# GpSimd weight split and rotary combine issued as column halves

A Trainium2 kernel in raw Bass, reviewed for correctness before it was run.

## The reference

~~~python
import jax, jax.numpy as jnp
from jax import lax
import numpy as np
import math
D_MODEL = 1024
BATCH = 1
SEQ = 1024
DEPTH = 1
HEAD_DIM = 64
A_HEADS = 8
B_HEADS = 8
IDX_HEADS = 8
IDX_DIM = 64
DILATED_PATTERNS = ((128, 1), (512, 4), (2048, 16))
TOPK_MAX = 256
D_A = A_HEADS * HEAD_DIM
D_B = B_HEADS * HEAD_DIM
D_FF = ((8 * D_MODEL + 767) // 768) * 256
ROPE_THETA = 10000.0
RMS_EPS = 1e-6
BLOCK = 128
ATTN_SCALE = HEAD_DIM ** -0.5
IDX_SCALE = (IDX_DIM ** -0.5) * (IDX_HEADS ** -0.5)
IN_SPLITS = (D_A, D_A, D_A, D_B, HEAD_DIM, HEAD_DIM, IDX_HEADS * IDX_DIM, IDX_DIM, IDX_HEADS, D_MODEL, D_MODEL)
IN_OFFSETS = tuple(int(o) for o in np.cumsum(IN_SPLITS)[:-1])
D_IN = int(sum(IN_SPLITS))
def rmsnorm(x, g):
    x32 = x.astype(jnp.float32)
    y = x32 * lax.rsqrt(jnp.mean(x32 * x32, axis=-1, keepdims=True) + RMS_EPS)
    return (y * g.astype(jnp.float32)).astype(x.dtype)
def rope(z, pos):
    half = z.shape[-1] // 2
    inv_freq = ROPE_THETA ** (-jnp.arange(half, dtype=jnp.float32) / half)
    ang = pos.astype(jnp.float32)[:, None] * inv_freq[None, :]
    cos = jnp.cos(ang)[None, :, None, :]
    sin = jnp.sin(ang)[None, :, None, :]
    z32 = z.astype(jnp.float32)
    z1, z2 = z32[..., :half], z32[..., half:]
    return jnp.concatenate([z1 * cos - z2 * sin, z2 * cos + z1 * sin], axis=-1).astype(z.dtype)
def dilated_window_attention(q, k, v, window, dilation):
    B, T, H, hd = q.shape
    steps = window // dilation
    seg = dilation * BLOCK
    t_pad = -(-T // seg) * seg
    m_len = t_pad // dilation
    nb = m_len // BLOCK
    def to_blocks(z):
        z = jnp.pad(z, ((0, 0), (0, t_pad - T), (0, 0), (0, 0)))
        z = z.reshape(B, m_len, dilation, H, hd).transpose(0, 2, 3, 1, 4)
        return z.reshape(B, dilation, H, nb, BLOCK, hd)
    qb, kb, vb = to_blocks(q), to_blocks(k), to_blocks(v)
    def with_prev(z):
        prev = jnp.pad(z[:, :, :, :-1], ((0, 0), (0, 0), (0, 0), (1, 0), (0, 0), (0, 0)))
        return jnp.concatenate([prev, z], axis=4)
    k2, v2 = with_prev(kb), with_prev(vb)
    s = jnp.einsum('brhnqd,brhnkd->brhnqk', qb, k2).astype(jnp.float32) * ATTN_SCALE
    qi = jnp.arange(BLOCK)[:, None]
    kj = jnp.arange(2 * BLOCK)[None, :]
    dist = qi + BLOCK - kj
    band = (dist >= 0) & (dist <= steps)
    has_prev = (jnp.arange(nb)[:, None, None] > 0) | (kj >= BLOCK)[None]
    mask = band[None] & has_prev
    s = jnp.where(mask, s, -jnp.inf)
    m = jnp.max(s, axis=-1, keepdims=True)
    p = jnp.exp(s - m)
    den = jnp.sum(p, axis=-1, keepdims=True)
    o = jnp.einsum('brhnqk,brhnkd->brhnqd', p.astype(v.dtype), v2).astype(jnp.float32) / den
    lse = (m + jnp.log(den))[..., 0]
    o = o.reshape(B, dilation, H, m_len, hd).transpose(0, 3, 1, 2, 4).reshape(B, t_pad, H, hd)[:, :T]
    lse = lse.reshape(B, dilation, H, m_len).transpose(0, 3, 1, 2).reshape(B, t_pad, H)[:, :T]
    return o, lse
def dilated_mixture(q, k, v):
    outs, lses = [], []
    for window, dilation in DILATED_PATTERNS:
        o, l = dilated_window_attention(q, k, v, window, dilation)
        outs.append(o)
        lses.append(l)
    w = jax.nn.softmax(jnp.stack(lses, axis=0), axis=0)
    return jnp.sum(w[..., None] * jnp.stack(outs, axis=0), axis=0)
def indexed_sparse_attention(q, k, v, qi, ki, wi):
    B, T, H, hd = q.shape
    topk = min(TOPK_MAX, T // 4)
    nb = T // BLOCK
    key_pos = jnp.arange(T)
    def blocks(z):
        return jnp.moveaxis(z.reshape((B, nb, BLOCK) + z.shape[2:]), 1, 0)
    def one_block(args):
        q_blk, qi_blk, wi_blk, start = args
        q_pos = start + jnp.arange(BLOCK)
        causal = key_pos[None, :] <= q_pos[:, None]
        dots = jnp.einsum('bqhd,bsd->bqhs', qi_blk, ki).astype(jnp.float32)
        score = jnp.einsum('bqh,bqhs->bqs', wi_blk.astype(jnp.float32), jax.nn.relu(dots)) * IDX_SCALE
        score = jnp.where(causal[None], score, -jnp.inf)
        _, sel = lax.top_k(score, topk)
        valid = sel <= q_pos[None, :, None]
        k_sel = jax.vmap(lambda kk, ii: kk[ii])(k, sel)
        v_sel = jax.vmap(lambda vv, ii: vv[ii])(v, sel)
        s = jnp.einsum('bqhd,bqkd->bhqk', q_blk, k_sel).astype(jnp.float32) * ATTN_SCALE
        s = jnp.where(valid[:, None], s, -jnp.inf)
        p = jax.nn.softmax(s, axis=-1)
        return jnp.einsum('bhqk,bqkd->bqhd', p.astype(v.dtype), v_sel)
    starts = jnp.arange(nb, dtype=jnp.int32) * BLOCK
    out = lax.map(one_block, (blocks(q), blocks(qi), blocks(wi), starts))
    return jnp.moveaxis(out, 0, 1).reshape(B, T, H, hd)
def first_inputs(seed: int = 0) -> dict:
    key = jax.random.key(seed)
    ks = jax.random.split(key, 12)
    f32 = jnp.float32
    def dense(k, shape, fan_in):
        return jax.random.normal(k, shape, f32) * fan_in ** -0.5
    def gain(k, shape):
        return 1.0 + 0.02 * jax.random.normal(k, shape, f32)
    return {
        'x': jax.random.normal(ks[0], (BATCH, SEQ, D_MODEL), f32),
        'norm_mix': gain(ks[1], (DEPTH, D_MODEL)),
        'w_in': dense(ks[2], (DEPTH, D_MODEL, D_IN), D_MODEL),
        'w_up_a': dense(ks[3], (DEPTH, D_A, D_MODEL), D_A),
        'w_up_b': dense(ks[4], (DEPTH, D_B, D_MODEL), D_B),
        'w_out': dense(ks[5], (DEPTH, D_MODEL, D_MODEL), D_MODEL),
        'norm_ffn': gain(ks[6], (DEPTH, D_MODEL)),
        'w_gate': dense(ks[7], (DEPTH, D_MODEL, D_FF), D_MODEL),
        'w_up': dense(ks[8], (DEPTH, D_MODEL, D_FF), D_MODEL),
        'w_down': dense(ks[9], (DEPTH, D_FF, D_MODEL), D_FF),
        'norm_final': gain(ks[10], (D_MODEL,)),
    }
def first_block(x, norm_mix, w_in, w_up_a, w_up_b, w_out, norm_ffn, w_gate, w_up, w_down, norm_final):
    B, T, _ = x.shape
    pos = jnp.arange(T, dtype=jnp.int32)
    for layer in range(DEPTH):
        h = rmsnorm(x, norm_mix[layer])
        proj = h @ w_in[layer]
        qa, ka, va, qb, kb, vb, qi, ki, wi, ga, gb = jnp.split(proj, IN_OFFSETS, axis=-1)
        qa = rope(qa.reshape(B, T, A_HEADS, HEAD_DIM), pos)
        ka = rope(ka.reshape(B, T, A_HEADS, HEAD_DIM), pos)
        va = va.reshape(B, T, A_HEADS, HEAD_DIM)
        y_a = dilated_mixture(qa, ka, va).astype(x.dtype).reshape(B, T, D_A)
        qb = rope(qb.reshape(B, T, B_HEADS, HEAD_DIM), pos)
        kb = rope(kb[:, :, None], pos)[:, :, 0]
        qi = rope(qi.reshape(B, T, IDX_HEADS, IDX_DIM), pos)
        ki = rope(ki[:, :, None], pos)[:, :, 0]
        y_b = indexed_sparse_attention(qb, kb, vb, qi, ki, wi).reshape(B, T, D_B)
        merged = jax.nn.sigmoid(ga) * (y_a @ w_up_a[layer]) + jax.nn.sigmoid(gb) * (y_b @ w_up_b[layer])
        x = x + merged @ w_out[layer]
        h = rmsnorm(x, norm_ffn[layer])
        x = x + (jax.nn.silu(h @ w_gate[layer]) * (h @ w_up[layer])) @ w_down[layer]
    return rmsnorm(x, norm_final)
MLA_HEADS = 4
MLA_NOPE = 128
MLA_ROPE = 64
MLA_V = 128
Q_LORA = D_MODEL // 4
KV_LORA = D_MODEL // 8
MLA_QK = MLA_NOPE + MLA_ROPE
MLA_WIDTH = MLA_HEADS * MLA_V
DIFF_HEADS = 4
DIFF_D = 64
DIFF_V = 2 * DIFF_D
DIFF_QK_WIDTH = DIFF_HEADS * 2 * DIFF_D
DIFF_WIDTH = DIFF_HEADS * DIFF_V
MIX_WIDTH = MLA_WIDTH + DIFF_WIDTH
IN_WIDTH = Q_LORA + KV_LORA + MLA_ROPE + 2 * DIFF_QK_WIDTH + DIFF_WIDTH
SPLITS = (Q_LORA, Q_LORA + KV_LORA, Q_LORA + KV_LORA + MLA_ROPE,
          Q_LORA + KV_LORA + MLA_ROPE + DIFF_QK_WIDTH,
          Q_LORA + KV_LORA + MLA_ROPE + 2 * DIFF_QK_WIDTH)
D_FF_2 = 4 * D_MODEL
N_BUCKETS = 32
MAX_DISTANCE = 128
EPS = 1e-6
Q_BLOCK = 128
def _rmsnorm(x, w):
    x32 = x.astype(jnp.float32)
    y = x32 * lax.rsqrt(jnp.mean(x32 * x32, axis=-1, keepdims=True) + EPS)
    return (y * w.astype(jnp.float32)).astype(x.dtype)
def _rotate_half(x):
    x1, x2 = jnp.split(x, 2, axis=-1)
    return jnp.concatenate([-x2, x1], axis=-1)
def _rope_tables(seq, dtype):
    inv = ROPE_THETA ** (-jnp.arange(0, MLA_ROPE, 2, dtype=jnp.float32) / MLA_ROPE)
    ang = jnp.arange(seq, dtype=jnp.float32)[:, None] * inv[None, :]
    ang = jnp.concatenate([ang, ang], axis=-1)
    return jnp.cos(ang).astype(dtype), jnp.sin(ang).astype(dtype)
def _t5_bucket(rel):
    half = N_BUCKETS // 2
    ret = jnp.where(rel > 0, half, 0)
    n = jnp.abs(rel)
    max_exact = half // 2
    large = max_exact + (jnp.log(jnp.maximum(n, 1).astype(jnp.float32) / max_exact)
                         / math.log(MAX_DISTANCE / max_exact)
                         * (half - max_exact)).astype(jnp.int32)
    large = jnp.minimum(large, half - 1)
    return ret + jnp.where(n < max_exact, n, large)
def _query_blocks(q):
    b, s = q.shape[:2]
    qb = q.reshape((b, s // Q_BLOCK, Q_BLOCK) + q.shape[2:])
    return jnp.moveaxis(qb, 1, 0)
def _merge_blocks(o):
    o = jnp.moveaxis(o, 0, 1)
    return o.reshape((o.shape[0], o.shape[1] * o.shape[2]) + o.shape[3:])
def _mla_attention(q, k, v):
    scale = MLA_QK ** -0.5
    def one(qblk):
        s = jnp.einsum('bqhd,bkhd->bhqk', qblk, k).astype(jnp.float32) * scale
        p = jax.nn.softmax(s, axis=-1).astype(v.dtype)
        return jnp.einsum('bhqk,bkhd->bqhd', p, v)
    return _merge_blocks(lax.map(one, _query_blocks(q)))
def _diff_attention(q, k, v, rel_bias, lam):
    seq = q.shape[1]
    scale = DIFF_D ** -0.5
    kpos = jnp.arange(seq, dtype=jnp.int32)
    starts = jnp.arange(seq // Q_BLOCK, dtype=jnp.int32) * Q_BLOCK
    table = rel_bias.astype(jnp.float32)
    def one(args):
        qblk, start = args
        qpos = start + jnp.arange(Q_BLOCK, dtype=jnp.int32)
        bucket = _t5_bucket(kpos[None, :] - qpos[:, None])
        bias = jnp.moveaxis(table[bucket], -1, 0)
        s = jnp.einsum('bqhmd,bkhmd->bmhqk', qblk, k).astype(jnp.float32) * scale + bias
        p = jax.nn.softmax(s, axis=-1)
        a = p[:, 0] - lam * p[:, 1]
        return jnp.einsum('bhqk,bkhd->bqhd', a.astype(v.dtype), v)
    return _merge_blocks(lax.map(one, (_query_blocks(q), starts)))
def second_inputs(seed: int = 0) -> dict:
    key = jax.random.key(seed)
    ks = jax.random.split(key, 24)
    f32 = jnp.float32
    def w(k, shape, fan_in):
        return jax.random.normal(k, shape, f32) * fan_in ** -0.5
    def gain(k, shape):
        return 1.0 + 0.02 * jax.random.normal(k, shape, f32)
    L = DEPTH
    return {
        "x": jax.random.normal(ks[0], (BATCH, SEQ, D_MODEL), f32),
        "attn_norm_w": gain(ks[1], (L, D_MODEL)),
        "w_in": w(ks[2], (L, D_MODEL, IN_WIDTH), D_MODEL),
        "q_a_norm_w": gain(ks[3], (L, Q_LORA)),
        "w_uq": w(ks[4], (L, Q_LORA, MLA_HEADS * MLA_QK), Q_LORA),
        "kv_a_norm_w": gain(ks[5], (L, KV_LORA)),
        "w_ukv": w(ks[6], (L, KV_LORA, MLA_HEADS * (MLA_NOPE + MLA_V)), KV_LORA),
        "mla_q_norm_w": gain(ks[7], (L, MLA_QK)),
        "mla_k_norm_w": gain(ks[8], (L, MLA_QK)),
        "diff_q_norm_w": gain(ks[9], (L, DIFF_D)),
        "diff_k_norm_w": gain(ks[10], (L, DIFF_D)),
        "lambda_q1": 0.1 * jax.random.normal(ks[11], (L, DIFF_D), f32),
        "lambda_k1": 0.1 * jax.random.normal(ks[12], (L, DIFF_D), f32),
        "lambda_q2": 0.1 * jax.random.normal(ks[13], (L, DIFF_D), f32),
        "lambda_k2": 0.1 * jax.random.normal(ks[14], (L, DIFF_D), f32),
        "diff_out_norm_w": gain(ks[15], (L, DIFF_V)),
        "w_out": w(ks[16], (L, MIX_WIDTH, D_MODEL), MIX_WIDTH),
        "mlp_norm_w": gain(ks[17], (L, D_MODEL)),
        "w_up": w(ks[18], (L, D_MODEL, D_FF_2), D_MODEL),
        "w_down": w(ks[19], (L, D_FF_2, D_MODEL), D_FF_2),
        "rel_bias": 0.5 * jax.random.normal(ks[20], (N_BUCKETS, DIFF_HEADS), f32),
    }
def second_block(x, attn_norm_w, w_in, q_a_norm_w, w_uq, kv_a_norm_w, w_ukv,
              mla_q_norm_w, mla_k_norm_w, diff_q_norm_w, diff_k_norm_w,
              lambda_q1, lambda_k1, lambda_q2, lambda_k2, diff_out_norm_w,
              w_out, mlp_norm_w, w_up, w_down, rel_bias):
    b, s, _ = x.shape
    cos, sin = _rope_tables(s, x.dtype)
    for layer in range(DEPTH):
        lam_init = 0.8 - 0.6 * math.exp(-0.3 * layer)
        h = _rmsnorm(x, attn_norm_w[layer])
        proj = h @ w_in[layer]
        c_q, c_kv, k_rope, dq, dk, dv = jnp.split(proj, SPLITS, axis=-1)
        q = (_rmsnorm(c_q, q_a_norm_w[layer]) @ w_uq[layer]).reshape(b, s, MLA_HEADS, MLA_QK)
        q_nope, q_rope = q[..., :MLA_NOPE], q[..., MLA_NOPE:]
        q_rope = q_rope * cos[:, None, :] + _rotate_half(q_rope) * sin[:, None, :]
        kv = (_rmsnorm(c_kv, kv_a_norm_w[layer]) @ w_ukv[layer]).reshape(b, s, MLA_HEADS, MLA_NOPE + MLA_V)
        k_nope, v_mla = kv[..., :MLA_NOPE], kv[..., MLA_NOPE:]
        k_rope = k_rope * cos + _rotate_half(k_rope) * sin
        k_rope = jnp.broadcast_to(k_rope[:, :, None, :], (b, s, MLA_HEADS, MLA_ROPE))
        q_m = _rmsnorm(jnp.concatenate([q_nope, q_rope], axis=-1), mla_q_norm_w[layer])
        k_m = _rmsnorm(jnp.concatenate([k_nope, k_rope], axis=-1), mla_k_norm_w[layer])
        o_mla = _mla_attention(q_m, k_m, v_mla).reshape(b, s, MLA_WIDTH)
        dq = _rmsnorm(dq.reshape(b, s, DIFF_HEADS, 2, DIFF_D), diff_q_norm_w[layer])
        dk = _rmsnorm(dk.reshape(b, s, DIFF_HEADS, 2, DIFF_D), diff_k_norm_w[layer])
        dv = dv.reshape(b, s, DIFF_HEADS, DIFF_V)
        lam = (jnp.exp(jnp.sum(lambda_q1[layer].astype(jnp.float32) * lambda_k1[layer].astype(jnp.float32)))
               - jnp.exp(jnp.sum(lambda_q2[layer].astype(jnp.float32) * lambda_k2[layer].astype(jnp.float32)))
               + lam_init)
        o_d = _diff_attention(dq, dk, dv, rel_bias, lam)
        o_diff = (_rmsnorm(o_d, diff_out_norm_w[layer]) * (1.0 - lam_init)).reshape(b, s, DIFF_WIDTH)
        x = x + jnp.concatenate([o_mla, o_diff], axis=-1) @ w_out[layer]
        h = _rmsnorm(x, mlp_norm_w[layer])
        x = x + jnp.square(jax.nn.relu(h @ w_up[layer])) @ w_down[layer]
    return x
def setup_inputs(seed=0):
    out = dict(first_inputs(seed))
    for name, value in second_inputs(seed + 1).items():
        if name != "x":
            out[name + "_2"] = value
    return out
def reference(
    x, norm_mix, w_in, w_up_a, w_up_b, w_out, norm_ffn, w_gate, w_up, w_down, norm_final,
    attn_norm_w_2, w_in_2, q_a_norm_w_2, w_uq_2, kv_a_norm_w_2, w_ukv_2, mla_q_norm_w_2,
    mla_k_norm_w_2, diff_q_norm_w_2, diff_k_norm_w_2, lambda_q1_2, lambda_k1_2, lambda_q2_2,
    lambda_k2_2, diff_out_norm_w_2, w_out_2, mlp_norm_w_2, w_up_2, w_down_2, rel_bias_2,
):
    x = first_block(
        x, norm_mix, w_in, w_up_a, w_up_b, w_out, norm_ffn, w_gate, w_up, w_down, norm_final,
    )
    return second_block(
        x, attn_norm_w_2, w_in_2, q_a_norm_w_2, w_uq_2, kv_a_norm_w_2, w_ukv_2, mla_q_norm_w_2,
        mla_k_norm_w_2, diff_q_norm_w_2, diff_k_norm_w_2, lambda_q1_2, lambda_k1_2, lambda_q2_2,
        lambda_k2_2, diff_out_norm_w_2, w_out_2, mlp_norm_w_2, w_up_2, w_down_2, rel_bias_2,
    )
_drawn_inputs = setup_inputs
def setup_inputs(seed=0):
    import zlib
    import numpy as np
    out = dict(_drawn_inputs(seed))
    spreads = {}
    factors = {'norm_mix': 4.861,
     'norm_ffn': 2.951,
     'attn_norm_w_2': 2.816,
     'q_a_norm_w_2': 8.0,
     'kv_a_norm_w_2': 8.0,
     'mla_q_norm_w_2': 8.0,
     'mla_k_norm_w_2': 8.0,
     'diff_q_norm_w_2': 5.674,
     'diff_k_norm_w_2': 6.226,
     'diff_out_norm_w_2': 41.178,
     'mlp_norm_w_2': 9.195}
    for name, (base, spread) in spreads.items():
        noise = np.random.default_rng([zlib.crc32(name.encode()), seed]).standard_normal(out[name].shape)
        drawn = base * np.exp(spread * noise) if base else spread * noise
        out[name] = __import__('jax').numpy.asarray(drawn.astype(out[name].dtype))
    for name, factor in factors.items():
        out[name] = (out[name] * factor).astype(out[name].dtype)
    return out
~~~

## The kernel before

This version passed the check below.

Parts that the change does not touch are left out, as marked.

~~~python
from contextlib import ExitStack
import math
import numpy as np
import concourse.bass as bass
from concourse import mybir
F32 = mybir.dt.float32
F32R = mybir.dt.float32r
I32 = mybir.dt.int32
ACT = mybir.ActivationFunctionType
ALU = mybir.AluOpType
AX = mybir.AxisListType
P = 128
T = 1024
D = 1024
QT = T // P
DC = D // P
HALF = 512
CH = P * DC
HD = 64
TOPK = 256
D_FF = 2816
D_FF2 = 4096
EPS = 1e-6
ATTN_SCALE = HD ** -0.5
IDX_SCALE = (HD ** -0.5) * (8 ** -0.5)
MLA_QK = 192
MLA_SCALE = MLA_QK ** -0.5
LAM_INIT = 0.8 - 0.6 * math.exp(0.0)
MASKED = -1e30
UNREACHABLE = -3e38
SPAN = 1920
QA, KA, VA, QB, KB, VB, QI, KI, WI, GA, GB = 0, 512, 1024, 1536, 2048, 2112, 2176, 2688, 2752, 2760, 3784
CQ, CKV, KR, DQ, DK, DV = 0, 256, 384, 448, 960, 1472
GAINS = {"mix": (0, 8), "ffn": (8, 8), "final": (16, 8), "attn2": (24, 8), "mlp2": (32, 8), "q_a": (40, 2),
# ... lines 35 to 75 left out
def _emit(nc, ctx, known, a):
# ... lines 77 to 79 left out
    K = 1024
# ... lines 81 to 136 left out
    NB = {"x": X0, "r": R0}
# ... lines 138 to 176 left out
    HI_Q, LO_Q, HI_K, LO_K = (64, 16, 100), (68, 20, 92), (72, 24, 104), (76, 28, 96)
# ... lines 178 to 186 left out
    B_AT = {B11: G2, T1: G2 + 8 * K, B21: G2 + 16 * K, T2: G2 + 24 * K, B22: G1, T4: G1 + 8 * K, T3: G1 + 16 * K}
# ... lines 188 to 199 left out
    READ_AT = {2: 1, 4: 2, 3: 3, 6: 5, 5: 7}
    big = [ctx.enter_context(nc.psum_tensor(f"big{s}", [P, T], F32)) for s in range(2)]
    tbank = [ctx.enter_context(nc.psum_tensor(f"tbank{s}", [P, HALF], F32)) for s in range(2)]
    obank = [ctx.enter_context(nc.psum_tensor(f"obank{s}", [P, HALF], F32)) for s in range(2)]
    def dram(name, shape):
        return nc.dram_tensor(name, shape, F32, kind="Internal").ap()
# ... lines 206 to 210 left out
    def sig(name):
        return Signal(ctx.enter_context(nc.semaphore(name)), known.setdefault(name, {}))
# ... lines 213 to 295 left out
    BLOCKED = ["mlp1", "mlp2"]
    groups1 = [(0, 8), (8, 4), (12, 4), (16, 6)] if "mlp1" in BLOCKED else [(0, 8), (8, 8), (16, 6)]
    groups2 = [(8 * n, 8) for n in range(4)]
    OUT_OF = {"mlp1": "out", "mlp2": "out2"}
# ... lines 300 to 327 left out
    S = []
# ... lines 329 to 602 left out
    W = {name: w for w, name in enumerate(order)}
    NW = len(order)
# ... lines 605 to 707 left out
    TURNS = [("kr",), ("uqr", 0), ("uqr", 1)]
# ... lines 709 to 711 left out
    def load_bias(sp, h):
        sp.wait_ge(*s_brep.at(3))
        rows = b_spill[h][127:127 + P * (2 * T - 1)].rearrange("(p m) -> p m", p=P)
        sp.dma_start(dbias[h % 2][:, :], rows[:, 0:SPAN]).then_inc(*s_bl[h % 2].mark(h, by=16))
    def x_banks(j):
        if j % 3 == 2:
# ... lines 718 to 728 left out
    def _(pe):
# ... lines 730 to 744 left out
        def weave(points=1, pairs=0):
# ... lines 746 to 749 left out
            if job["done"] == 0:
                pe.wait_ge(s_wlo.sem, w + 1)
                take(job["key"], job["by"])
                job["bank"] = pair[job["key"]]
# ... lines 754 to 771 left out
        def weight_job(name, key, m, terms, by=s_rel, end=True):
# ... lines 773 to 776 left out
            w = W[name]
            pe.wait_ge(s_wlo.sem, w + 1)
            out = take(key, by)
            passes(out, m, w % 2, terms).then_inc(*s_big.mark(*key))
# ... lines 781 to 817 left out
        for stage, *x in S:
# ... lines 819 to 1008 left out
            elif stage in BLOCKED:
# ... lines 1010 to 1051 left out
                for gi, (f0, fn) in enumerate(groups1 if one else groups2):
# ... lines 1053 to 1056 left out
                    if gi == 3 and not one:
                        s_big.count = b1
                        for j in range(DC):
                            pe.wait_ge(s_wlo.sem, w1 + j + 1)
                            pe.wait_ge(*(s_rel.at(stage, j - 2) if j >= 2 else s_rel.at(stage, "part", gi - 1, DC - 2 + j)))
                            ready = (lambda k: s_xlo.at(stage, f0 + k)) if j == 0 else None
# ... lines 1063 to 1068 left out
                    with pe.Fori(0, DC // 2, 1) as i:
                        for u in range(2):
                            pe.wait_ge(s_wlo.sem, i * 2 + (w1 + u + 1))
                            pe.wait_ge(s_rel.sem, i * 2 + (r1 + u - 1))
                            if gi == 0:
# ... lines 1074 to 1087 left out
            elif stage in ("mlp1", "mlp2"):
# ... lines 1089 to 1094 left out
                for gi, (f0, fn) in enumerate(groups):
# ... lines 1096 to 1100 left out
                    with pe.Fori(0, n_up // 2, 1) as i:
                        for u in range(2):
                            pe.wait_ge(s_wlo.sem, i * 2 + (w0 + u + 1))
                            pe.wait_ge(s_rel.sem, i * 2 + (r0 + u - 1))
                            passes(big[(p0 + u) % 2], P, (w0 + u) % 2, chunk_terms(g2h, g2l)).then_inc(s_big.sem, 1)
# ... lines 1106 to 1112 left out
                    with pe.Fori(0, n_down // 2, 1) as i:
                        for u in range(2):
                            pe.wait_ge(s_wlo.sem, i * 2 + (w1 + u + 1))
                            pe.wait_ge(s_rel.sem, i * 2 + (r1 + u - 1))
                            ready = (lambda k: (s_mgl.sem, a1 + k + 1) if k >= fn - 2 else None) if u == 0 else (lambda k: None)
# ... lines 1118 to 1153 left out
    def _(act):
        tn, pn, rn = [0], [0], [0]
        pt_log = []
        def split(w):
# ... lines 1158 to 1162 left out
            n = narrow.get(order[w], CH)
            act.activation(w_hi[w % 2][:, 0:n], w_raw[w % 2][:, 0:n], ACT.Copy).then_inc(*s_whi.mark(w))
        def norm(key, j, xj, ready, gain, dest, free=(), scale=1.0):
            act.wait_ge(*ready)
            for f in free:
# ... lines 1168 to 1171 left out
            for part in ("square", "hi") if last else ("hi", "square"):
                if part == "hi" and dest is not None:
                    act.activation(dest, xj, ACT.Copy, scale=gains[:, g:g + 1]).then_inc(*s_nh.mark(key, j))
                if part == "square":
                    if j >= 2:
                        act.wait_ge(*(s_ssd if key == "attn2" else s_ss).at(key, j - 2))
                    act.activation(n["sq"][j % 2][:, :], xj, ACT.Square, scale=scale).then_inc(*s_sq.mark(key, j))
        def weight_hi(stage, q, n):
# ... lines 1180 to 1187 left out
            act.activation(ah[q][:, :], az[q][:, :] if src is None else src, ACT.Copy).then_inc(*s_ah.mark(stage, q, n))
        def read_bank(key, dest, width, free=()):
            act.wait_ge(*s_tb.at(*key))
            for f in free:
                act.wait_ge(*f)
            src = tbank[tn[0] % 2][:, 0:width]
            if len(dest.shape) == 3:
                src = src.rearrange("p (i m) -> p i m", i=dest.shape[1])
            act.activation(dest, src, ACT.Copy).then_inc(*s_te.mark(*key))
            tn[0] += 1
        def root(key, mean, dest, free=(), final=None):
            final = dest if final is None else final
            if rt_log:
# ... lines 1201 to 1203 left out
            for f in free:
                act.wait_ge(*f)
            act.activation(dest, big[pair[key]][:, :], ACT.Ln, scale=mean, bias=eps_c[:, :]).then_inc(*s_arel.mark(*key))
            act.wait_ge(*s_arel.at(*key))
            act.activation(final, dest, ACT.Exp, scale=-0.5).then_inc(*s_r.mark(*key))
        def exp_ln_tables():
            act.preload_act_table_set("natural_log_exp_and_others")
        swap_log, rt_log = [], []
        def take_out(key, rows):
            act.wait_ge(*s_big.at(*key))
            if key == ("qi0",):
                act.wait_ge(*s_xsp[5].at("xin", 5))
            if swap_log:
                act.wait_ge(*s_swap.at(*swap_log[-1]))
                act.wait_ge(*(s_hn if swap_log[-1] in (("kiwi",), ("kbvb",)) else cos_of(swap_log[-1])).at(*swap_log[-1]))
            act.activation(zb[0:rows, :], big[pair[key]][0:rows, :], ACT.Copy).then_inc(*s_arel.mark(*key))
            swap_log.append(key)
        exps, scales = [], []
# ... lines 1222 to 1234 left out
        for stage, *x in S:
# ... lines 1236 to 1247 left out
            if stage == "gate":
# ... lines 1249 to 1253 left out
                else:
                    act.wait_ge(*s_rot.at("qb2"))
                act.activation(gst(j)[:, :], big[pair[(name,)]][:, :], ACT.Copy).then_inc(*s_arel.mark(name))
            if stage == "iparts":
                c, = x
                act.wait_ge(*s_rot.at(f"qi{c}"))
                if c >= 2:
                    act.wait_ge(*s_big.at("idx", c - 2, 1, QT - 1))
# ... lines 1262 to 1398 left out
            elif stage in BLOCKED:
# ... lines 1400 to 1406 left out
                w1 = first_down(stage)
                def read(m, q, dest, scale=1.0):
                    act.wait_ge(s_st.sem, st0 + 7 * m + q + 1)
                    act.activation(dest, tbank[q][:, :], ACT.Copy, scale=scale).then_inc(*s_ar.mark(stage, m, q))
                def act_hi(gi, k):
                    gh, gl = down_buffers(stage, gi)
# ... lines 1413 to 1478 left out
            elif stage in ("mlp1", "mlp2"):
# ... lines 1480 to 1482 left out
                for gi, (f0, fn) in enumerate(groups1 if one else groups2):
# ... lines 1484 to 1492 left out
                    with act.Fori(0, n_up // 2, 1) as i:
                        for u in range(2):
                            sl = (w0 + u + 1) % 2
                            act.wait_ge(w_in_dma[sl].sem, i * 16 + (l0[sl] + 16 * (1 + (u == 1))))
                            act.wait_ge(s_big.sem, i * 2 + (b0 + u))
                            act.activation(w_hi[sl][:, :], w_raw[sl][:, :], ACT.Copy).then_inc(s_whi.sem, 1)
                            if one and u == 0:
                                act.wait_ge(s_rel.sem, i * 2 + (r0 + 1))
# ... lines 1501 to 1517 left out
                    else:
                        l1 = [w_in_dma[s].base("before", w1) for s in range(2)]
                        s_whi.count += DC
                        with act.Fori(0, DC // 2, 1) as i:
                            for u in range(2):
                                sl = (w0 + u + 1) % 2
                                act.wait_ge(w_in_dma[sl].sem, i * 16 + (l1[sl] + 16 * (1 + (u == 1))))
                                act.wait_ge(s_big.sem, i * 2 + (b1 + u))
                                act.activation(w_hi[sl][:, :], w_raw[sl][:, :], ACT.Copy).then_inc(s_whi.sem, 1)
            elif stage == "dsq" and x[0] != "do":
                which, h = x
# ... lines 1529 to 1554 left out
            elif stage == "mn0":
# ... lines 1556 to 1563 left out
                if which == "q":
                    r = slice(HD * (h % 2), HD * (h % 2) + HD)
                    act.wait_ge(*s_rot.at("uqr", 1))
                    if h:
                        act.wait_ge(*s_hn.at("mk", h - 1))
                    act.activation(mrt[h][r, :], mqr[h // 2][r, :], ACT.Square)
                else:
                    act.wait_ge(*(s_hn.at("mq", h) if h else s_rot.at("uqr", 0)))
                    act.activation(mrz[0:HD, :], krb[0:HD, :], ACT.Square)
                act.activation(sqz[:, :], (qz if which == "q" else kz)[h][:, :], ACT.Square).then_inc(*s_msq.mark(which, h))
# ... lines 1574 to 1600 left out
    def _(dve):
# ... lines 1602 to 1605 left out
        on = [0]
        def rope(key, z, rows, ready):
            if rot_log:
                dve.wait_ge(*s_rot.at(*rot_log[-1]))
            else:
                for n in range(3):
# ... lines 1612 to 1615 left out
            dve.wait_ge(*ready)
            dve.tensor_tensor(rot1[0:rows, :], z[0:rows, :], cosr[0:rows, :], ALU.mult).then_inc(*s_cos.mark(*key))
        def norm_lo(key, j, xj, gain, hi, lo):
            g = GAINS[gain][0] + j
            dve.wait_ge(*s_nh.at(key, j))
            dve.scalar_tensor_tensor(out=lo, in0=xj, scalar=gains[:, g:g + 1], in1=hi.bitcast(F32), op0=ALU.mult,
                                     op1=ALU.subtract).then_inc(*s_nl.mark(key, j))
        def block_operands(stage, key, j):
            jj = j % 4
            gain = lambda at_j: gains[:, GAINS[key][0] + at_j:GAINS[key][0] + at_j + 1]
            def half_lo(q, at_j, part):
                dve.wait_ge(*s_bh.at(stage, q, at_j % 4))
                dve.scalar_tensor_tensor(out=bl[q][:, at_j % 4, :], in0=xres[:, at_j, part], scalar=gain(at_j),
                                         in1=bh[q][:, at_j % 4, :].bitcast(F32), op0=ALU.mult,
                                         op1=ALU.subtract).then_inc(*s_blo.mark(stage, q))
            if j < 4:
                dve.tensor_tensor(bz[T1][:, jj, :], xres[:, j, 0:HALF], xres[:, j, HALF:T],
                                  ALU.subtract).then_inc(*s_bf.mark(stage, T1, jj))
                half_lo(B11, j, slice(0, HALF))
            else:
# ... lines 1636 to 1640 left out
                dve.tensor_tensor(bl[T1][:, jj, :], bz[T1][:, jj, :], bh[T1][:, jj, :].bitcast(F32),
                                  ALU.subtract).then_inc(*s_blo.mark(stage, T1))
                half_lo(B21, j, slice(0, HALF))
            if j == DC - 1:
                for n in range(4):
                    half_lo(B22, 4 + n, slice(HALF, T))
                for q, at_j in ((T4, 4), (T3, 0)):
                    for n in range(4):
                        dve.scalar_tensor_tensor(out=bz[q][:, n, :], in0=xres[:, at_j + n, 0:HALF], scalar=gain(at_j + n),
                                                 in1=bz[T2][:, n, :], op0=ALU.mult,
                                                 op1=ALU.subtract).then_inc(*s_bf.mark(stage, q))
        def sum_squares_2(j):
            sq, total = nb_of("attn2")["sq"][j % 2][:, :], ss_of("attn2")[:, :]
# ... lines 1654 to 1656 left out
            else:
                dve.wait_ge(*s_ssd.at("attn2", j - 1))
                dve.tensor_tensor(total, total, sq, ALU.add).then_inc(*s_ssd.mark("attn2", j))
        def scaled(key, dest, ps, r, *free):
            dve.wait_ge(*s_big.at(*key))
            for f in free:
                dve.wait_ge(*f)
            dve.tensor_tensor(dest, ps, r, ALU.mult).then_inc(*s_rel.mark(*key))
        def out_copied(j):
            dve.wait_ge(*s_big.at("yout", j))
# ... lines 1667 to 1673 left out
        for stage, *x in S:
# ... lines 1675 to 1681 left out
            elif stage == "biasrow":
# ... lines 1683 to 1690 left out
                dve.tensor_tensor(tabr[32:HD, :], tabf[32:HD, :], tabh[32:HD, :].bitcast(F32),
                                  ALU.subtract).then_inc(*s_mm.mark("tabr"))
            elif stage == "lam":
                dve.wait_ge(*s_arel.at("lam"))
                dve.scalar_tensor_tensor(out=lam_e[:, 2:3], in0=lam_e[:, 1:2], scalar=LAM_INIT, in1=lam_e[:, 0:1],
                                         op0=ALU.subtract, op1=ALU.subtract).then_inc(*s_fin.mark("lam"))
            elif stage == "xin":
                j, = x
# ... lines 1699 to 1741 left out
            elif stage == "kbvb":
                rope(("kbvb",), zb, HD, s_arel.at("kbvb"))
                dve.wait_ge(*s_tb.at("t", "va3", 1))
                dve.tensor_tensor(vf[HD:P, :], zb[HD:P, :], r_rep[HD:P, :], ALU.mult).then_inc(*s_hn.mark("kbvb"))
            elif stage == "lin":
                name, = x
# ... lines 1748 to 1760 left out
            elif stage == "cnorm":
# ... lines 1762 to 1764 left out
                dve.scalar_tensor_tensor(out=cll[n][:, :], in0=cqf[n][:, :], scalar=gains[:, g:g + 1], in1=clh[n][:, :].bitcast(F32),
                                         op0=ALU.mult, op1=ALU.subtract).then_inc(*s_nl.mark("c", n))
            elif stage == "dv0":
                for n in range(2):
# ... lines 1769 to 1803 left out
            elif stage == "iparts":
                c, = x
                for m in range(2):
                    r = slice(HD * m, HD * m + HD)
                    dve.wait_ge(*s_ih.at(c, m))
                    dve.tensor_tensor(qil[c % 2][r, :], qab[c % 2][r, :], qst[c % 2][m][r, :].bitcast(F32),
                                      ALU.subtract).then_inc(*s_il.mark(c, m))
            elif stage == "kparts":
                dve.wait_ge(*s_ih.at("k"))
                dve.tensor_tensor(kil[:, :], kib[:, :], kih[:, :].bitcast(F32), ALU.subtract).then_inc(*s_il.mark("k"))
            elif stage == "fill":
                dve.wait_ge(*s_xsp[4].at("xin", 4))
# ... lines 1816 to 1826 left out
            elif stage == "topk":
                if x[0] <= late_pieces < x[1] or x[0] == late_pieces:
                    dve.wait_ge(*s_rot.at("qb2"))
                for n in range(x[0], x[1]):
                    kind, *what = search[n]
# ... lines 1832 to 1948 left out
            elif stage in ("ysplit", "y2split"):
                for j in x or range(DC):
# ... lines 1951 to 1954 left out
                    dve.wait_ge(*s_yh.at(*key))
                    dve.tensor_tensor(lo, src, hi.bitcast(F32), ALU.subtract).then_inc(*s_yl.mark(*key))
            elif stage == "up":
                j, = x
# ... lines 1959 to 1976 left out
            elif stage in BLOCKED:
# ... lines 1978 to 1983 left out
                def block_lo(q):
                    dve.wait_ge(*(s_bh.at(out_stage, q, 3) if q == T2 else s_bh.at(out_stage, q)))
                    dve.wait_ge(*s_bf.at(out_stage, T3))
                    dve.tensor_tensor(bl[q][:, :, :], bz[q][:, :, :], bh[q][:, :, :].bitcast(F32),
                                      ALU.subtract).then_inc(*s_blo.mark(out_stage, q))
                banks = {2: obank[0][:, :], 3: obank[1][:, :], 4: big[1 - p0][:, 0:HALF], 5: big[1 - p0][:, HALF:T], 6: big[p0][:, 0:HALF]}
                c11, c12, c21, c22 = (crow[r][:, HALF * h:HALF * h + HALF] for r in range(2) for h in range(2))
                def add(m, what, dest, one_, other, *waits, op=ALU.add):
                    for w in waits:
                        dve.wait_ge(*w)
                    if isinstance(other, int):
                        dve.wait_ge(s_st.sem, st0 + 7 * m + other + 1)
                    dve.tensor_tensor(dest, one_, banks[other] if isinstance(other, int) else other, op).then_inc(*s_dr.mark(stage, m, what))
                def act_lo(gi, k):
                    gh, gl = down_buffers(stage, gi)
                    f = groups[gi][0] + k
                    dve.wait_ge(*s_mgh.at(stage, f))
                    dve.tensor_tensor(gl[:, k, :], gl[:, k, :].bitcast(F32), gh[:, k, :].bitcast(F32),
                                      ALU.subtract).then_inc(*s_xlo.mark(stage, f))
                def form(m, r):
                    c = crow[r][:, :]
# ... lines 2005 to 2070 left out
            elif stage in ("mlp1", "mlp2"):
                one = stage == "mlp1"
                for gi, (f0, fn) in enumerate(groups1 if one else groups2):
# ... lines 2074 to 2077 left out
                    r0 = s_rel.loop(stage, "up", gi, total=n_up)
                    a0, g0, q0 = s_mgl.base(stage, gi), s_sg.base(stage, gi), s_rot.base(stage, gi)
                    if one:
                        with dve.Fori(0, fn, 1) as i:
# ... lines 2082 to 2084 left out
                            dve.wait_ge(s_big.sem, i * 2 + (b0 + 2))
                            dve.wait_ge(s_rot.sem, i + (q0 + 1))
                            dve.wait_ge(s_mgl.sem, i + a0)
                            dve.tensor_tensor(tact[:, :], big[1 - p0][:, :], tsil[:, :], ALU.mult).then_inc(s_rel.sem, 1)
# ... lines 2089 to 2132 left out
                    h, = x
                    key, gain, z, out = ("donorm", h), "dout", yd[:, h, :], ("do", h)
                rt = head_norm(which, h)[1] if stage == "dnorm" else out_norm(h)[1]
                dve.wait_ge(*s_r.at(*key))
                gcol = GAINS[gain][0]
                dve.scalar_tensor_tensor(out=z, in0=z, scalar=gains[:, gcol:gcol + 1], in1=rt[:, :], op0=ALU.mult,
                                         op1=ALU.mult).then_inc(*s_hn.mark(*out))
            elif stage == "ksum" or (stage == "mn0" and x != ["k", 0]):
                which, h = x if stage == "mn0" else ("k", 0)
                r = slice(HD * (h % 2), HD * (h % 2) + HD)
                rows = r if which == "q" else slice(0, HD)
                dve.wait_ge(*s_msq.at(which, h))
                sqz, mrz = norm_bufs(which, h)
                dve.tensor_tensor(sqz[rows, :], sqz[rows, :], mrz[rows, :], ALU.add).then_inc(*s_mm.mark("mn", which, h))
            elif stage == "mn2":
                which, h = x
                dve.wait_ge(*s_r.at("mn", which, h))
                g = GAINS[f"m{which}_r"][0]
                mrz = norm_bufs(which, h)[1]
                if which == "q":
                    r = slice(HD * (h % 2), HD * (h % 2) + HD)
                    if h:
                        dve.wait_ge(*s_mlo.at(h - 1))
                    src, dest, weight, root_ = mqr[h // 2][r, :], qrt[h][r, :], gains[r, g:g + 1], mrt[h][r, :]
                else:
                    src, dest, weight, root_ = krb[:, :], rkz[h % 2][:, :], gains[:, g:g + 1], mrz[:, :]
                dve.scalar_tensor_tensor(out=dest, in0=src, scalar=weight, in1=root_, op0=ALU.mult,
                                         op1=ALU.mult).then_inc(*s_hn.mark(f"m{which}r", h))
                z = (qz if which == "q" else kz)[h][:, :]
                g = GAINS[f"m{which}_n"][0]
                dve.scalar_tensor_tensor(out=z, in0=z, scalar=gains[:, g:g + 1], in1=mrz[:, :], op0=ALU.mult,
                                         op1=ALU.mult).then_inc(*s_hn.mark(f"m{which}", h))
            elif stage == "mn3" and x[0] == "k":
                h = x[1]
                dve.wait_ge(*s_mhi.at("k", "rope", h))
                dve.tensor_tensor(rkl[h % 2][:, :], rkz[h % 2][:, :], rk[h % 2][:, :].bitcast(F32), ALU.subtract).then_inc(*s_mlk.mark("k", h))
                dve.wait_ge(*s_mhi.at("k", h))
                dve.tensor_tensor(knl[h][:, :], kz[h][:, :], knh[h][:, :].bitcast(F32), ALU.subtract).then_inc(*s_mlk.mark("kr", h))
    @block.gpsimd
    def _(pool):
        def split(w):
            if w >= NW:
                return
            s, n = w % 2, narrow.get(order[w], CH)
            pool.wait_ge(s_whi.sem, w + 1)
            pool.tensor_tensor(w_lo[s][:, 0:n], w_raw[s][:, 0:n], w_hi[s][:, 0:n].bitcast(F32), ALU.subtract).then_inc(*s_wlo.mark(w))
        def weight_sum(stage, n, q, a, b, op, *waits):
            for w in waits:
                pool.wait_ge(*w)
            dest = s2t if q == S2 else a_ops[last_outs(stage)[1] % 2][2][q]
            pool.tensor_tensor(dest[:, :], a, b, op).then_inc(*s_as.mark(stage, q, n))
        def weight_lo(stage, n, q):
            ah, al, az = a_ops[last_outs(stage)[1] % 2]
            src = block_source(q, *u_raw[n % 2])
            pool.wait_ge(*s_ah.at(stage, q, n))
            if q in (S1, S4, S3):
                pool.wait_ge(*s_as.at(stage, S2 if q == S1 else q, n))
            pool.tensor_tensor(al[q][:, :], az[q][:, :] if src is None else src, ah[q][:, :].bitcast(F32),
                               ALU.subtract).then_inc(*s_al.mark(stage, n, q))
        def weight_lo_early(stage, n):
            az, (raw0, raw1) = a_ops[last_outs(stage)[1] % 2][2], u_raw[n % 2]
            weight_sum(stage, n, S1, raw1[:, 0:HALF], raw1[:, HALF:T], ALU.add,
                       s_ur[n % 2][0].at(stage, n), s_ur[n % 2][1].at(stage, n), slot_free(stage, S1, n))
            weight_sum(stage, n, S2, az[S1][:, :], raw0[:, 0:HALF], ALU.subtract, s_as.at(stage, S1, n),
                       *([s_al.at(stage, n - 1, S2)] if n else []))
            weight_lo(stage, n, A11)
            weight_lo(stage, n, S1)
        def weight_lo_middle(stage, n):
            weight_sum(stage, n, S4, s2t[:, :], u_raw[n % 2][0][:, HALF:T], ALU.subtract, slot_free(stage, S4, n))
            weight_lo(stage, n, A12)
            weight_lo(stage, n, S4)
        def weight_lo_late(stage, n):
            raw0, raw1 = u_raw[n % 2]
            weight_lo(stage, n, S2)
            weight_lo(stage, n, A22)
            weight_sum(stage, n, S3, raw1[:, 0:HALF], raw0[:, 0:HALF], ALU.subtract, slot_free(stage, S3, n))
            weight_lo(stage, n, S3)
        def add_squares(key, j):
            if key in ("ffn", "mlp2") and j == DC - 1:
                return
            n = nb_of(key)
            pool.wait_ge(*s_sq.at(key, j))
            sq = n["sq"][j % 2][:, :]
            if j == 0:
                ins = pool.tensor_copy(ss_of(key)[:, :], sq)
            else:
                pool.wait_ge(*s_ss.at(key, j - 1))
                ins = pool.tensor_tensor(ss_of(key)[:, :], ss_of(key)[:, :], sq, ALU.add)
            ins.then_inc(*s_ss.mark(key, j))
        def rope_add(key, dest, rows, free):
            pool.wait_ge(*s_swap.at(*key))
            if by_pool(key):
                pool.wait_ge(s_rot.sem, s_rot.count)
            if by_pool(key):
                pool.tensor_tensor(rot1[0:rows, :], zb[0:rows, :], cosr[0:rows, :], ALU.mult).then_inc(*s_cosp.mark(*key))
            pool.wait_ge(*cos_of(key).at(*key))
            pool.tensor_tensor(rot2[0:rows, :], rot2[0:rows, :], sinr[0:rows, :], ALU.mult).then_inc(*s_sin.mark(*key))
            pool.wait_ge(*s_sin.at(*key))
            for f in free:
                pool.wait_ge(*f)
            pool.tensor_tensor(dest[0:rows, :], rot1[0:rows, :], rot2[0:rows, :], ALU.add).then_inc(*s_rot.mark(*key))
        def turn(key, *waits):
            z, part, dest = turn_of(key)
            for w in waits:
                pool.wait_ge(*w)
            pool.wait_ge(s_rot.sem, s_rot.count)
            pool.tensor_tensor(turned[:, :], z[:, :], cos2[:, :], ALU.mult).then_inc(*s_cosp.mark(*key))
            pool.wait_ge(*s_turn[TURNS.index(key) % 2].at(*key))
            pool.tensor_tensor(part[:, :], part[:, :], sin2[:, :], ALU.mult).then_inc(*s_sin.mark(*key))
            pool.wait_ge(*s_cosp.at(*key))
            pool.wait_ge(*s_sin.at(*key))
            pool.tensor_tensor(dest[:, :], turned[:, :], part[:, :], ALU.add).then_inc(*s_rot.mark(*key))
        for stage, *x in S:
            if weights_at(stage, x) and in_turn(W[weights_at(stage, x)] + 1):
                split(W[weights_at(stage, x)] + 1)
            if stage == "xin":
                add_squares("mix", x[0])
                if x[0] == DC // 2:
                    split(0)
            elif stage == "gate":
                z, name = gst(x[0]), chunk_of(stage, x)
                pool.wait_ge(*s_arel.at(name))
                pool.tensor_tensor(z[:, :], z[:, :], r_rep[:, :], ALU.mult).then_inc(*s_gt.mark(name))
            elif stage == "rope":
                name, = x
                dest, free = rope_dest(name)
                rope_add((name,), dest, P, [s_big.at(*k) if s == "big" else s_stk[k % 2].at(k) for s, k in free])
            elif stage == "kiwi":
                rope_add(("kiwi",), kib, HD, [])
            elif stage == "kbvb":
                rope_add(("kbvb",), kbb, HD, [s_oe.at(a_steps[2][-1])])
            elif stage == "krope":
                turn(("kr",), s_rel.at("kr"), s_tabl.at("b2"), s_hn.at("dk", 3))
            elif stage == "uqr":
                for pr in range(2):
                    turn(("uqr", pr), s_rel.at("uqr", pr))
            elif stage == "mn3" and x[0] == "q":
                h = x[1]
                r = slice(HD * (h % 2), HD * (h % 2) + HD)
                pool.wait_ge(*s_mhi.at("q", "rope", h))
                pool.wait_ge(s_wlo.sem, s_wlo.count)
                pool.tensor_tensor(qrl[h][r, :], qrt[h][r, :], rq[h % 2][r, :].bitcast(F32), ALU.subtract).then_inc(*s_mlq.mark("rope", h))
                pool.wait_ge(*s_mhi.at("q", h))
                pool.wait_ge(*s_mlq.at("rope", h))
                pool.tensor_tensor(qnl[h][:, :], qz[h][:, :], qnh[h][:, :].bitcast(F32), ALU.subtract).then_inc(*s_mlq.mark("q", h))
            elif stage == "up":
                j, = x
                pool.wait_ge(*s_mgh.at("m", j))
                pool.tensor_tensor(g1l[:, j, :], ta[:, :], g1h[:, j, :].bitcast(F32), ALU.subtract).then_inc(*s_mgl.mark("m", j))
            elif stage in ("out", "out2"):
                add_squares("ffn" if stage == "out" else "mlp2", x[0])
# ... lines 2284 to 2305 left out
            elif stage in ("mlp1", "mlp2"):
                one = stage == "mlp1"
                for gi, (f0, fn) in enumerate(groups1 if one else groups2):
# ... lines 2309 to 2313 left out
                    if one:
                        s_rot.loop(stage, gi, total=fn)
                    s_wlo.count += n_up
                    with pool.Fori(0, n_up // 2, 1) as i:
                        for u in range(2):
                            sl = (w0 + u + 1) % 2
                            pool.wait_ge(s_whi.sem, i * 2 + (w0 + u + 2))
                            pool.tensor_tensor(w_lo[sl][:, :], w_raw[sl][:, :], w_hi[sl][:, :].bitcast(F32),
                                               ALU.subtract).then_inc(s_wlo.sem, 1)
                            if one and u == 0:
                                pool.wait_ge(s_sg.sem, i + (g0 + 1))
                                pool.tensor_tensor(tsil[:, :], tsil[:, :], r_rep[:, :], ALU.mult).then_inc(s_rot.sem, 1)
                            elif one:
                                pool.wait_ge(s_mgh.sem, i + (h0 + 1))
                                pool.tensor_tensor(g1l[:, i, :], tact[:, :], g1h[:, i, :].bitcast(F32),
                                                   ALU.subtract).then_inc(s_mgl.sem, 1)
                            else:
                                pool.wait_ge(s_mgh.sem, i * 2 + (h0 + u + 1))
                                pool.tensor_tensor(g1l[:, i * 2 + u, :], tact[:, :], g1h[:, i * 2 + u, :].bitcast(F32),
                                                   ALU.subtract).then_inc(s_mgl.sem, 1)
                    w1 = w0 + n_up
                    if last:
# ... lines 2336 to 2339 left out
                    else:
                        s_wlo.count += DC
                        with pool.Fori(0, DC // 2, 1) as i:
                            for u in range(2):
                                sl = (w0 + u + 1) % 2
                                pool.wait_ge(s_whi.sem, i * 2 + (w1 + u + 2))
                                pool.tensor_tensor(w_lo[sl][:, :], w_raw[sl][:, :], w_hi[sl][:, :].bitcast(F32),
                                                   ALU.subtract).then_inc(s_wlo.sem, 1)
    @block.sync
    def _(sp):
        def load(w):
            if w >= NW:
                return
            if w >= 2:
                sp.wait_ge(s_wlo.sem, w - 1)
            w_in_dma[w % 2].known[("before", w)] = w_in_dma[w % 2].count
            for dst, src in pieces[order[w]](w % 2):
                sp.dma_start(dst, src).then_inc(*w_in_dma[w % 2].mark(w, by=16))
        def column(name, col, rows, src, n=1, done=s_cst[3]):
            sp.dma_start(gains[rows[0]:rows[1], col:col + n], src, allow_slow_non_contiguous=True).then_inc(*done.mark(by=16))
        swap_log = []
        def swap_turn(key):
# ... lines 2362 to 2364 left out
            if n >= 2:
                sp.wait_ge(*s_rot.at(*TURNS[n - 2]))
            for b in range(0, P, 32):
                o = b + 32 if b % HD == 0 else b - 32
                sp.dma_start(part[b:b + 32, :], z[o:o + 32, :]).then_inc(*s_turn[n % 2].mark(*key, by=16))
        def swap(key, z, rows, ready):
            sp.wait_ge(*ready)
            if swap_log:
                sp.wait_ge(*s_rot.at(*swap_log[-1]))
            for b in range(0, rows, 32):
                e = b + 32 if b % HD == 0 else b - 32
                sp.dma_start(rot2[b:b + 32, :], z[e:e + 32, :]).then_inc(*s_swap.mark(*key, by=16))
            swap_log.append(key)
        def x_tile(j):
# ... lines 2379 to 2410 left out
        for stage, *x in S:
# ... lines 2412 to 2450 left out
            elif stage in ("kiwi", "kbvb"):
                buf = kib if stage == "kiwi" else kbb
                sp.wait_ge(*s_rot.at(stage))
                sp.dma_start(buf[HD:P, :], buf[0:HD, :]).then_inc(*s_dup.mark(stage, by=16))
            elif stage == "gate":
# ... lines 2456 to 2475 left out
            elif stage in BLOCKED:
# ... lines 2477 to 2480 left out
                def up_weights(n):
# ... lines 2482 to 2485 left out
                    else:
                        sp.wait_ge(s_wlo.sem, last_outs(stage)[1] + 1)
                    for t in range(2):
                        w, f = ((a["w_gate"][0], a["w_up"][0])[t], n) if one else (a["w_up_2"][0], 2 * n + t)
# ... lines 2490 to 2526 left out
            elif stage in ("mlp1", "mlp2"):
                one = stage == "mlp1"
                for gi, (f0, fn) in enumerate(groups1 if one else groups2):
# ... lines 2530 to 2535 left out
                    with sp.Fori(skip, n_up // 2, 1) as i:
                        for u in range(2):
                            sp.wait_ge(s_wlo.sem, i * 2 + (w0 + u - 1))
                            f = (i + f0) * P if one else (i * 2 + (f0 + u)) * P
                            src = ups[u].rearrange("(k p) m -> p k m", p=P)[:, :, bass.ds(f, P)]
# ... lines 2541 to 2547 left out
                    with sp.Fori(0, DC // 2, 1) as i:
                        for u in range(2):
                            sp.wait_ge(s_wlo.sem, i * 2 + (w1 + u - 1))
                            src = down[P * f0:P * (f0 + fn), :].rearrange("(k p) m -> p k m", p=P)[:, :, bass.ds((i * 2 + u) * P, P)]
                            sp.dma_start(raw((w1 + u) % 2, fn, P), src).then_inc(w_in_dma[(w1 + u) % 2].sem, 16)
# ... lines 2553 to 2593 left out
_INS = ["x", "norm_mix", "w_in", "w_up_a", "w_up_b", "w_out", "norm_ffn", "w_gate", "w_up", "w_down", "norm_final",
# ... lines 2595 to 2597 left out
def kernel(**inputs):
# ... lines 2599 to 2603 left out
    for _ in range(2):
        nc = _bacc.Bacc("TRN2", target_bir_lowering=False, num_devices=1)
        a = {n: nc.dram_tensor(f"in_{n}", v.shape, F32, kind="ExternalInput").ap() for n, v in arrays.items()}
        a["out"] = nc.dram_tensor("out_0", (1, T, D), F32, kind="ExternalOutput").ap()
# ... lines 2608 to 2611 left out
~~~

## The change

The GpSimd engine computes the low parts of the streamed weights (`w_lo = w_raw - w_hi`) and the multiplies and add of the rotary embedding, each as one wide `tensor_tensor`. The change issues each of these as two instructions over the left and right column halves. Each GpSimd instruction then holds the SBUF port pair it shares with VectorE for about half as long. The semaphore protocol stays the same: one increment per operation, attached to the second half.

~~~diff
--- before.py
+++ after.py
@@ -2174,9 +2174,11 @@
             if w >= NW:
                 return
             s, n = w % 2, narrow.get(order[w], CH)
             pool.wait_ge(s_whi.sem, w + 1)
-            pool.tensor_tensor(w_lo[s][:, 0:n], w_raw[s][:, 0:n], w_hi[s][:, 0:n].bitcast(F32), ALU.subtract).then_inc(*s_wlo.mark(w))
+            for half in (slice(0, n // 2), slice(n // 2, n)):
+                ins = pool.tensor_tensor(w_lo[s][:, half], w_raw[s][:, half], w_hi[s][:, half].bitcast(F32), ALU.subtract)
+            ins.then_inc(*s_wlo.mark(w))
         def weight_sum(stage, n, q, a, b, op, *waits):
             for w in waits:
                 pool.wait_ge(*w)
             dest = s2t if q == S2 else a_ops[last_outs(stage)[1] % 2][2][q]
@@ -2223,15 +2225,21 @@
             pool.wait_ge(*s_swap.at(*key))
             if by_pool(key):
                 pool.wait_ge(s_rot.sem, s_rot.count)
             if by_pool(key):
-                pool.tensor_tensor(rot1[0:rows, :], zb[0:rows, :], cosr[0:rows, :], ALU.mult).then_inc(*s_cosp.mark(*key))
+                for half in (slice(0, HALF), slice(HALF, T)):
+                    ins = pool.tensor_tensor(rot1[0:rows, half], zb[0:rows, half], cosr[0:rows, half], ALU.mult)
+                ins.then_inc(*s_cosp.mark(*key))
             pool.wait_ge(*cos_of(key).at(*key))
-            pool.tensor_tensor(rot2[0:rows, :], rot2[0:rows, :], sinr[0:rows, :], ALU.mult).then_inc(*s_sin.mark(*key))
+            for half in (slice(0, HALF), slice(HALF, T)):
+                ins = pool.tensor_tensor(rot2[0:rows, half], rot2[0:rows, half], sinr[0:rows, half], ALU.mult)
+            ins.then_inc(*s_sin.mark(*key))
             pool.wait_ge(*s_sin.at(*key))
             for f in free:
                 pool.wait_ge(*f)
-            pool.tensor_tensor(dest[0:rows, :], rot1[0:rows, :], rot2[0:rows, :], ALU.add).then_inc(*s_rot.mark(*key))
+            for half in (slice(0, HALF), slice(HALF, T)):
+                ins = pool.tensor_tensor(dest[0:rows, half], rot1[0:rows, half], rot2[0:rows, half], ALU.add)
+            ins.then_inc(*s_rot.mark(*key))
         def turn(key, *waits):
             z, part, dest = turn_of(key)
             for w in waits:
                 pool.wait_ge(*w)
~~~

## The check

The check is the build for the chip, then a run in the instruction-level simulator with its race detector on. The run must end, and the outputs must be finite and agree with the reference within bounds. The ways it can end:

A. it passes
B. a data race: two accesses to the same memory (SBUF, PSUM or DRAM) that nothing orders, a PSUM bank conflict among them
C. a semaphore race: a wait that different increments can meet, or an increment or clear that is not ordered with a wait and can change what the wait sees
D. deadlock or hang: instructions wait on each other for ever, whether the build finds the cycle, the simulator stops, or the run times out
E. NaN or inf turns up in an output or on the way
F. wrong values: finite, but they differ from the reference by more than the check allows
G. a read of memory that was never written or still holds another tile's data, or an access out of bounds
H. the build refuses the kernel: no space, an operand or instruction that the hardware rules do not allow, or a check of the builder such as low-precision accumulation
I. the chip stops the program with an error

## The review, before the run

**What a semaphore now means (least trusted place).** In `split` and `rope_add` the first half carries no increment. `ins.then_inc(*s_wlo.mark(w))` sits on the second half alone. Every consumer of the left half therefore relies on GpSimd instructions completing in order.

The Trainium skill's page "TensorE: Matmul & The Clock Gate" says each Q7 core is strictly FIFO. "GPSIMD Engine Reference" says an instruction completes only when all eight cores are done and its writes have landed. Both halves cover the same partitions, so each core finishes its share of the first half before the second. Completion of the second half therefore implies the first.

The race detector must accept that reasoning too, and the passing version gives two signs that it does:
- ACT writes `mrt[h][r, :]` or `mrz[0:HD, :]` with no increment and marks `s_msq` only on the following `sqz` square. DVE then reads `mrz` after waiting on `s_msq` alone.
- On GpSimd itself, `split(w)` and `split(w+1)` both increment `s_wlo`, with only `s_whi` waits shown in front. PE's `s_wlo >= w + 1` is sound only if GpSimd increments arrive in order.

**The missing barrier between GpSimd instructions.** A GpSimd instruction that reads what a different core wrote in the previous one needs a wait. Within each pair the halves touch disjoint columns, `0:n//2` and `n//2:n`, or `0:512` and `512:1024`. Neither half reads the other's output. The in-place `rot2 *= sinr` is elementwise within its own half.

The real read-after-write, multiply into add, keeps `pool.wait_ge(*s_sin.at(*key))` and `cos_of(key)`. `s_sin` is met only after the second half of its multiply, and so is `cos_of(key)` where `by_pool(key)` holds.

**Counts.** `mark` is called once per operation, as before: `s_wlo` +1 per weight, and `s_cosp`, `s_sin` and `s_rot` +1 per key. The `Fori` bodies issue their own full-width `w_lo` instructions and are untouched, so offsets such as `w0 + u + 2` still match. No wait is added, removed or moved, so no new cycle can form.

**Buffer reuse.**
- `w_raw`: `load(w)` waits for `s_wlo >= w - 1`, which is the second half of weight `w-2`. Both halves have read the slot by then.
- `w_lo`: PE reads it after `s_wlo >= w + 1`. GpSimd overwrites it only after `s_whi >= w + 1`, the same guard as before, placed ahead of both halves.
- `zb`: `take_out` waits on `cos_of(...)` (or `s_hn`) before overwriting. On the GpSimd path that is now the second half's `s_cosp`.
- `rot1`: rewritten by GpSimd after `pool.wait_ge(s_rot.sem, s_rot.count)`, or by DVE after the last `s_rot`. Both halves of the add have read it.
- `rot2`: the swap DMA waits for the previous `s_rot`, so both reads are finished. Its own completion, `s_swap`, is awaited before either half.
- `dest`: every `free` wait stands before the loop, so the left half cannot write early. The `kib`/`kbb` duplication DMA waits on `s_rot`.

**Shapes and dtypes.** `T = 1024 = 2 * HALF`, so the rope halves cover every column. A full weight has `n = CH = 1024`, giving 512 + 512. For a narrow weight, `0:n//2` and `n//2:n` cover any `n` exactly, even an odd one. `w_lo[s][:, 0:n]` was already a two-dimensional slice. `dest[0:rows, :]` already had to match `rot1[0:rows, :]` in size, so `dest` is likely two-dimensional and 1024 wide. `rope_dest` is not shown, which leaves a small doubt. Bitcasts and partition starts are unchanged, and no PSUM operand appears.

**Uninitialised reads and numerics.** The union of bytes read and written is identical. Each element gets the same single operation, so results are bit-equal. There is no reduction whose order could change.

**Variable scope.** `ins` is local to each function and always bound, because both tuples have two members.

Chances: A 93%, B 3%, C 1%, D 0.5%, E 0.3%, F 0.5%, G 0.5%, H 1%, I 0.2%.

Forecast: A

## The result

The version passed the check. It also gave the right result on a Trainium2 chip.

## Which parts matter

Each of these was run through the same check:

- the change without its part at lines 2178 to 2178 (from `pool.tensor_tensor(w_lo[s][:, 0:n], w_raw[s][:, 0:n], w_hi[s][:, 0:n].`) of the kernel before: passed the check
- the change without its part at lines 2227 to 2229 (from `pool.tensor_tensor(rot1[0:rows, :], zb[0:rows, :], cosr[0:rows, :], AL`) of the kernel before: passed the check
- the change without its part at lines 2233 to 2233 (from `pool.tensor_tensor(dest[0:rows, :], rot1[0:rows, :], rot2[0:rows, :], `) of the kernel before: passed the check

## Why

The change keeps every wait and every count and alters only how many instructions stand behind one increment. Three things have to hold.

**One increment must cover both halves.** In `split` the left half is issued bare and `ins.then_inc(*s_wlo.mark(w))` follows the loop, so it is attached to the right half. PE reads all of `w_lo` after `pe.wait_ge(s_wlo.sem, w + 1)`, and sync reloads `w_raw` after `sp.wait_ge(s_wlo.sem, w - 1)`. Both need the left half to be finished when the right half completes. The Trainium skill's "GPSIMD Engine Reference" says core k serves the same 16 partitions of every instruction, starts N+1 only when its share of N is done, and that completion is joined over all eight cores. The halves cover the same partitions, so the order follows. The check, race detector on, reported nothing.

Hanging the increment on the left half would free PE and sync while the right half was still unwritten, which is a race (not run). Marking both halves would raise `s_wlo` by 2 per weight. Waits written as plain numbers, such as `w + 1`, would then be met when only about half of the weights up to `w` were done, before the low part they stand for existed (not run).

**The read after write in the rotary step must keep its waits.** The add reads `rot1` and `rot2`. Before it stand `pool.wait_ge(*cos_of(key).at(*key))` and `pool.wait_ge(*s_sin.at(*key))`. `s_sin` now rises after the right half of the `rot2` product, and `s_cosp` likewise for `rot1` when `by_pool(key)` holds. The waits sit outside the loops, so they precede both halves of the add.

Moving the add's `free` waits between its halves would put the left half's write to `dest` ahead of them (not run).

**Reused buffers must wait for the last half.** `rot2` is refilled by the swap DMA only after `sp.wait_ge(*s_rot.at(*swap_log[-1]))`. `rot1` is rewritten after `pool.wait_ge(s_rot.sem, s_rot.count)` on GpSimd, or after the last `s_rot` on VectorE. `s_rot` now means the right half of the add is done, so all reads of both buffers are over. `zb` is released through `s_swap` and `cos_of` (through `s_swap` and `s_hn` after `kiwi` and `kbvb`); where GpSimd makes the `rot1` product, `cos_of` now stands for its right half.

**The numbers.** `T = 1024` and `HALF = 512`, so the rotary halves tile every row. For the weights, `CH = 128 * 8 = 1024` gives 512 + 512, and `n // 2` used as both end and start covers any narrow `n` without gap or overlap. Each element gets the same single operation as before. The in-place `rot2` product is elementwise, so neither half touches the other's columns.

**What the runs settle.** The full change passed, and so did it without the `w_lo` part, without the `rot1` and `rot2` products' part (lines 2227 to 2229 hold both) and without the add's part. None of those three parts is needed for the rest to pass the check. All runs agree, so they do not show which ordering rule carries the result; that rests on reading the code. Neither the `rot1` split nor the `rot2` split was left out alone. `by_pool`, `cos_of` and `rope_dest` are left out above. No timing is shown, so whether the shorter instructions help VectorE is open.

## On a chip

A simulator pass leaves open whether the bare left half is always finished on silicon when the right half's increment fires, since eight GpSimd cores run it with no barrier between instructions. The skill page on GpSimd supports it, because both halves use the same partitions core by core, and the version gave the right result on a Trainium2 chip. Any effect on port contention between VectorE and GpSimd is not measured in anything shown.

## The review in hindsight

The forecast was right. The deciding step was asking what an increment on the second half alone promises, and closing it with "Both halves cover the same partitions, so each core finishes its share of the first half before the second." It then checked that the one true read after write keeps its waits.

Two supports are weaker than they read. The `mrt`/`mrz` precedent is on ScalarE, a single in-order queue, so it shows what the detector accepts there and says little about eight GpSimd cores; the `s_wlo` precedent on GpSimd is the relevant one.

The sentence about `Fori` bodies and `w0 + u + 2` cites the `elif stage in ("mlp1", "mlp2")` branch. `BLOCKED = ["mlp1", "mlp2"]` and the earlier `elif stage in BLOCKED` make that branch unreachable on the engines where both are printed; for GpSimd the lines just before it are left out. A live wait is PE's `pe.wait_ge(s_wlo.sem, i * 2 + (w1 + u + 1))` in the blocked branch, which still needs one increment per weight. The conclusion is unaffected.

## What to carry to other kernels

When one compute instruction is cut into pieces on one engine behind a single semaphore increment, put the increment on the last piece and keep every wait ahead of the first, so that counts stay as they were, and check that the engine finishes the pieces in order. This does not carry over to DMAs, whose completions are not in order even on one queue: there count each piece's completion. Check that no piece reads what another wrote; such a read needs a wait or an explicit drain. On GpSimd, check also that the pieces cover the same partitions. Then check that the pieces tile the range exactly, and follow each reused buffer to a wait that now stands for the last piece.
